# A change to a kernel

A Trainium2 kernel in raw Bass. Each change is traced through the code before it is run; then its result is given, and at the end why.

## The inputs

From the reference program:

~~~python
D_MODEL = 1024
BATCH = 1
SEQ = 256
DEPTH = 2
GRID_W = 64
N_META = 16
HEAD_DIM = 64
N_Q_HEADS = D_MODEL // HEAD_DIM
N_KV_HEADS = 4
GROUP = N_Q_HEADS // N_KV_HEADS
QKV_WIDTH = (N_Q_HEADS + 2 * N_KV_HEADS) * HEAD_DIM
Q_BLOCK = 128
ROPE_AXIS = HEAD_DIM // 2
ROPE_THETA = 10000.0
D_RNN = D_MODEL
N_RG_BLOCKS = 4
RG_BW = D_RNN // N_RG_BLOCKS
CONV_W = 4
CONV_LEFT = 2
RG_C = 8.0
D_FF = 2816
N_ATTN = (DEPTH + 1) // 2
N_REC = DEPTH // 2
NORM_EPS = 1e-6
kernel_name = "hybrid_gqa_rglru_macaron_encoder"
_drawn_inputs = setup_inputs
def setup_inputs(seed: int = 0) -> dict:
    key = jax.random.key(seed)
    ks = jax.random.split(key, 20)
    nrm = lambda k, shape, fan_in: jax.random.normal(k, shape, jnp.float32) * (fan_in ** -0.5)
    a0 = jax.random.uniform(ks[14], (N_REC, 2, D_RNN), jnp.float32, 0.9, 0.999)
    return {
        "x": jax.random.normal(ks[0], (BATCH, SEQ, D_MODEL), jnp.float32),
        "meta_tokens": jax.random.normal(ks[1], (N_META, D_MODEL), jnp.float32),
        "norm_gains": 1.0 + 0.05 * jax.random.normal(ks[2], (DEPTH, 6, D_MODEL), jnp.float32),
        "ffn_w_in": nrm(ks[3], (DEPTH, 2, D_MODEL, 2 * D_FF), D_MODEL),
        "ffn_w_out": nrm(ks[4], (DEPTH, 2, D_FF, D_MODEL), D_FF),
        "attn_w_qkv": nrm(ks[5], (N_ATTN, D_MODEL, QKV_WIDTH), D_MODEL),
        "attn_q_gain": 1.0 + 0.05 * jax.random.normal(ks[6], (N_ATTN, HEAD_DIM), jnp.float32),
        "attn_k_gain": 1.0 + 0.05 * jax.random.normal(ks[7], (N_ATTN, HEAD_DIM), jnp.float32),
        "attn_w_o": nrm(ks[8], (N_ATTN, N_Q_HEADS * HEAD_DIM, D_MODEL), N_Q_HEADS * HEAD_DIM),
        "rec_w_in": nrm(ks[9], (N_REC, D_MODEL, 2 * D_RNN), D_MODEL),
        "rec_conv_w": nrm(ks[10], (N_REC, CONV_W, D_RNN), CONV_W),
        "rec_conv_b": 0.01 * jax.random.normal(ks[11], (N_REC, D_RNN), jnp.float32),
        "rec_gate_w": nrm(ks[12], (N_REC, 2, 2, N_RG_BLOCKS, RG_BW, RG_BW), RG_BW),
        "rec_gate_b": 0.01 * jax.random.normal(ks[13], (N_REC, 2, 2, D_RNN), jnp.float32),
        "rec_lambda": jnp.log(a0) - jnp.log1p(-a0),
        "rec_w_out": nrm(ks[15], (N_REC, D_RNN, D_MODEL), D_RNN),
    }
def setup_inputs(seed=0):
    import zlib
    import numpy as np
    out = dict(_drawn_inputs(seed))
    spreads = {}
    factors = {'rec_conv_b': 4.296, 'rec_gate_b': 34.252}
    for name, (base, spread) in spreads.items():
        noise = np.random.default_rng([zlib.crc32(name.encode()), seed]).standard_normal(out[name].shape)
        drawn = base * np.exp(spread * noise) if base else spread * noise
        out[name] = __import__('jax').numpy.asarray(drawn.astype(out[name].dtype))
    for name, factor in factors.items():
        out[name] = (out[name] * factor).astype(out[name].dtype)
    return out
~~~

## The kernel

This version passes the check below. Parts that the changes do not touch are left out, as marked.

~~~python
from contextlib import ExitStack
import numpy as np
import concourse.bass as bass
from concourse import mybir
ALU = mybir.AluOpType
ACT = mybir.ActivationFunctionType
F32 = mybir.dt.float32
F32R = mybir.dt.float32r
AX_X = mybir.AxisListType.X
P = 128
D = 1024
KC = D // P
SEQ = 256
META = 16
L = SEQ + META
FF = 2816
FC = FF // P
HD = 64
NKV = 4
GROUP = 4
QT_N = D // P
KT_N = NKV * HD // P
QKT = KT_N + QT_N
# ... lines 24 to 29 left out
WEIGHT_SLOTS = 4
UNIT_TILES = 16
OUT_K = (6, 6, 5, 5)
TOK = [(0, P), (P, P), (2 * P, L - 2 * P)]
KT = 96
KTOK = [0, KT, L - KT]
OVERLAP = 2 * KT - KTOK[2]
FFN_IN_UNITS = FC
FFN_OUT_UNITS = 4 * len(OUT_K)
FFN_UNITS = FFN_IN_UNITS + FFN_OUT_UNITS
U_QKV = FFN_UNITS
U_WO = U_QKV + 6
U_FFN = [0, U_WO + 4, U_WO + 4 + FFN_UNITS, 0]
# ... lines 43 to 45 left out
U_FFN[3] = U_ROUT + 4
# ... lines 47 to 64 left out
    plan, last = [], {0: 0, 1: 0, 2: 0}
# ... lines 66 to 113 left out
def build(nc, x, meta, gains, ffn_in, ffn_out, w_qkv, q_gain, k_gain, w_o, rec_in, conv_w, conv_b,
          gate_w, gate_b, lam, rec_out, consts, out):
    ctx = ExitStack()
    with ctx:
# ... lines 118 to 122 left out
        with nc.sbuf_tensor("rout_x", [P, 2, KC * L], F32) as rout_x:
            pass
        xh, xl = sb("xh", [P, KC, L], F32R), sb("xl", [P, KC, L], F32R)
        raw = sb("raw", [P, WEIGHT_SLOTS, UNIT_TILES * P])
        with nc.sbuf_tensor("rout_w", [P, 2, WEIGHT_SLOTS, UNIT_TILES * P], F32) as rout_w:
            pass
        wh = sb("wh", [P, WEIGHT_SLOTS, UNIT_TILES * P], F32R)
        wl = sb("wl", [P, WEIGHT_SLOTS, UNIT_TILES * P], F32R)
# ... lines 131 to 142 left out
        rc_pre = sb("rc_pre", [KT, 3])
# ... lines 144 to 155 left out
        qg = sb("qg", [P, 2])
# ... lines 157 to 160 left out
        with nc.sbuf_tensor("ah", [P, FC, L], F32R) as ah, nc.sbuf_tensor("al", [P, FC, L], F32R) as al:
            pass
        with nc.sbuf_tensor("tok_in", [P, 3, D], F32) as tok_in, nc.sbuf_tensor("vrow", [96, 2, P], F32) as vrow:
            pass
        with nc.sbuf_tensor("qt", [P, QT_N, L], F32) as qt, nc.sbuf_tensor("kd", [P, NKV, L], F32) as kd, \
                nc.sbuf_tensor("vt", [KT, 3, NKV * HD], F32) as vt, nc.sbuf_tensor("pt", [KT, 2, 3, GROUP, L], F32) as pt:
            pass
        with nc.sbuf_tensor("xc", [P, NB, 2, L], F32) as xc, nc.sbuf_tensor("gr", [P, BLOCKS_HELD, 2, 2, L], F32) as gr, \
                nc.sbuf_tensor("gi", [P, BLOCKS_HELD, 2, 2, L], F32) as gi, nc.sbuf_tensor("gw", [P, BLOCKS_HELD, 2, 2, L], F32) as gw:
# ... lines 170 to 172 left out
                nc.psum_tensor("weighed", [P, 512], F32) as weighed, nc.psum_tensor("score_even", [P, 2, 512], F32) as score_even:
            pass
# ... lines 175 to 181 stand in the diff
        head_mean_w = cst[:, C_BONES:C_BONES + 2]
        mean_w = cst[:, C_ONES:C_ONES + 1]
        cos = cst[:, C_COS:C_COS + L]
        sin = cst[:, C_SIN:C_SIN + L]
        qp, qs, qn, qc = tmp[:, 0:2, :], tmp[:, 2:4, :], tmp[:, 4:6, :], tmp[:, 6:8, :]
        gp, sl, up, aa = qp, qs, qn, qc
# ... lines 188 to 196 left out
        wh_ready, w_ready, out_unit_used = sem("wh_ready"), sem("w_ready"), sem("out_unit_used")
# ... lines 198 to 206 left out
        qk_done, q_squared, q_gained, q_sum, q_step, q_root, q_rot, q_cos, q_sin, q_roped, q_spread, q_final = (sem(n) for n in (
            "qk_done", "q_squared", "q_gained", "q_sum", "q_step", "q_root", "q_rot", "q_cos", "q_sin", "q_roped", "q_spread", "q_final"))
        v_done, rsq_ready, v_ready, k_dup = (sem(n) for n in ("v_done", "rsq_ready", "v_ready", "k_dup"))
# ... lines 210 to 222 left out
        norm_q_sum, norm_q_root, norm_q_ready, shift_ready = (sem(n) for n in ("norm_q_sum", "norm_q_root", "norm_q_ready", "shift_ready"))
# ... lines 224 to 232 left out
        def slot(u):
            return u % WEIGHT_SLOTS
# ... lines 235 to 241 left out
        X_OF_FFN = (0, 2, 3, 5)
# ... lines 243 to 258 left out
        def _(sp):
# ... lines 260 to 264 left out
            def ffn(n):
                u0 = U_FFN[n]
# ... lines 267 to 288 left out
            def last_out(vout):
                sp.wait_ge(pv_done, 2 * NKV)
                sp.wait_ge(xr_done, KC)
                sp.dma_start(last_gain, gains[1, 5:6, :].broadcast_to([P, D])).then_inc(s_gain, 16)
                for half in range(2):
                    for j, kn in enumerate(LAST_K):
                        u = U_LAST + len(LAST_K) * half + j
                        sp.wait_ge(w_ready, u - WEIGHT_SLOTS + 1)
                        dst = raw[:, slot(u), 0:kn * 512].rearrange("p (k c) -> p k c", k=kn)
                        sp.dma_start(dst, vout[:, 4 * j:4 * j + kn, 512 * half:512 * half + 512]).then_inc(landed[slot(u)], 16)
            def vectors():
# ... lines 300 to 303 left out
                for row, gain in ((V_QG, q_gain), (V_KG, k_gain)):
                    sp.dma_start(vrow[row:row + 1, 1, :].rearrange("a (n p) -> a n p", n=2),
                                 gain.rearrange("(a b p) -> a b p", a=1, b=1).broadcast_to([1, 2, HD])).then_inc(s_vec, 16)
                sp.dma_start(cst[:, C_ROT:C_N], consts[:, C_ROT:C_N]).then_inc(s_rope, 16)
            sp.dma_start(tok_in[0:L - 2 * P, 2, :], x[2 * P - META:SEQ, :]).then_inc(s_xin, 16)
            sp.dma_start(tok_in[META:P, 0, :], x[0:P - META, :]).then_inc(s_xin, 16)
# ... lines 310 to 316 stand in the diff
                load(U_WO + j, 0, KC, v[:, :, 256 * j:256 * j + 256])
            ffn(1)
            ffn(2)
            v = rec_in.rearrange("(k p) c -> p k c", p=P)
            for j, what in enumerate(REC_ORDER):
# ... lines 322 to 324 left out
                else:
                    sp.wait_ge(w_ready, u - WEIGHT_SLOTS + 1)
                if what[0] == "g":
                    dst = raw[:, slot(u), :].rearrange("p (g k c) -> p g k c", g=4, k=2)
                    for g in range(4):
                        sp.dma_start(dst[:, g], gate_w[g // 2, g % 2, n].rearrange("(k p) c -> p k c", p=P)).then_inc(landed[slot(u)], 16)
                else:
                    c0 = (D if what[0] == "x" else 0) + 256 * n
                    dst = raw[:, slot(u), :].rearrange("p (k c) -> p k c", k=KC)
                    sp.dma_start(dst, v[:, :, c0:c0 + 256]).then_inc(landed[slot(u)], 16)
# ... lines 335 to 338 left out
            def next_input(j, col):
                u = U_FFN[3] + j
                sp.dma_start(raw[:, slot(u), :].rearrange("p (k c) -> p k c", k=KC), vin[:, :, col:col + 256]).then_inc(landed[slot(u)], 16)
# ... lines 342 to 346 left out
            sp.wait_ge(w_ready, U_REC + REC_ORDER.index("e2") + 1)
# ... lines 348 to 350 left out
            sp.wait_ge(w_ready, U_REC + REC_ORDER.index("e3") + 1)
# ... lines 352 to 356 left out
            for t in range(2):
                for half in range(2):
                    cols = slice(D // 2 * half, D // 2 * (half + 1))
# ... lines 360 to 363 left out
        def _(pe):
            def product(dst, u, tile, mh, ml, first, last):
                a = wh[:, slot(u), tile * P:(tile + 1) * P]
                b = wl[:, slot(u), tile * P:(tile + 1) * P]
                pe.matmul(dst, b, mh, start=first, stop=False)
                pe.matmul(dst, a, ml, start=False, stop=False)
                return pe.matmul(dst, a, mh, start=False, stop=last)
# ... lines 371 to 387 stand in the diff
                if done is not None and k == KC - 1:
                    for product_done in last:
                        product_done.then_inc(done, 1)
                return last
            def first_tiles(tiles):
                for k in range(KC):
                    if k % 4 == 0:
                        pe.wait_ge(w_ready if k else w_half, 1)
                    pe.wait_ge(xh_ready, k + 1)
                    for dst, u, m in tiles:
                        a, b = (v[:, slot(u), (2 * k + m) * P:(2 * k + m + 1) * P] for v in (wh, wl))
                        pe.matmul(dst, b, xh[:, k, :], start=k == 0, stop=False)
# ... lines 400 to 411 left out
            def mean_of_h(n):
                pe.wait_ge(hacc_step, 8 * n + 8)
                for c, a in enumerate(KTOK):
                    last = pe.matmul(SUM_PRE[0:KT, SC + c:SC + c + 1], hacc[:, a:a + KT], mean_w, start=True, stop=True)
                last.then_inc(pre_sum, 1)
            def spread_r(n):
                pe.wait_ge(rc_ready, n + 1)
                spread(SUM_PRE, rc_pre).then_inc(r_spread, 1)
            def ffn(n):
                u0, f0, x0, t0, pj = U_FFN[n], n * FC, X_OF_FFN[n] * KC, FFN_T0[n], X_OF_FFN[n]
                tiles = [[(bank[ffn_banks(m)[part]][:, t0:L], u0 + part, m) for m in range(2)] for part in range(2)]
                if n == 0:
                    first_tiles(tiles[0])
                for step in ([tiles[0] + tiles[1]] if n else tiles[1:]):
                    for k in range(KC):
                        if k == 0 and n == 0:
                            pe.wait_ge(w_half, 2)
                        elif k == (0 if n else 4):
                            pe.wait_ge(w_ready, step[-1][1] + 1)
# ... lines 431 to 437 stand in the diff
                def mtile(u, it, m, banks, f, before):
                    if before is not None:
                        pe.wait_ge(up_scaled, before + 1 + WEIGHT_SLOTS * it)
                    for part in range(2):
                        if m == 0:
                            pe.wait_ge(w_ready, u + 1 + part + WEIGHT_SLOTS * it)
# ... lines 444 to 450 stand in the diff
                    for j in range(2):
                        m = 2 * p + j
                        before = {2: None, 3: f0, 4: f0 + 1}.get(m, f0 + m - 2)
                        mtile(u0 + 2 * p, it, j, ffn_banks(m), f0 + m, before)
# ... lines 455 to 473 left out
                def group(g, it, banks, check):
                    k0 = 0
                    for j, kn in enumerate(OUT_K):
                        pe.wait_ge(w_ready, v0 + 4 * g + j + 1 + WEIGHT_SLOTS * it)
                        for m in range(2):
                            if check and j == 0:
                                pe.wait_ge(mg_ready, 8 * pj + 2 * g + m - 1 + 2 * it)
                            for k in range(kn):
                                if g == 0 and m == 0:
                                    pe.wait_ge(a_ready, f0 + k0 + k + 1)
# ... lines 484 to 535 left out
            def last_out(f0):
                def rows(half, t, j, k):
                    f, u = 4 * j + k, U_LAST + len(LAST_K) * half + j
                    if half == 0 and t == 0:
                        pe.wait_ge(a_ready, f0 + f + 1)
# ... lines 541 to 547 left out
                for half in range(2):
                    for j in range(n - 1 - half):
                        pe.wait_ge(w_ready, U_LAST + n * half + j + 1)
# ... lines 551 to 554 left out
                    pe.wait_ge(w_ready, U_LAST + n * half + n)
# ... lines 556 to 558 left out
                                last = rows(half, t, j, k)
                        last.then_inc(y_done, 1)
# ... lines 561 to 572 stand in the diff
                    dst = SUM_PRE[:, SC + 3:SC + 8]
                    for half in range(2):
                        pe.matmul(dst[:, 2 * half:2 * half + 2], hacc[:, P * half:P * half + P], mean_w.broadcast_to([P, 2]), start=True, stop=True)
                    for g in range(GROUP):
                        last = pe.matmul(dst[32 * g:32 * g + 32, 4:5], hacc[:, L - 32:L], mean_w, start=True, stop=True)
                    last.then_inc(norm_q_sum, 1)
                def head_means(t):
                    pe.wait_ge(q_squared, t + 1)
                    if t:
                        pe.wait_ge(q_step, 3 * t - 2)
                    if t < KT_N:
                        for c, a in enumerate(KTOK):
                            last = pe.matmul(QSUM[0:KT, 2 * c:2 * c + 2], qs[:, t % 2, a:a + KT], head_mean_w, start=True, stop=True)
                    else:
                        for half in range(2):
                            pe.matmul(QSUM[:, 2 * half:2 * half + 2], qs[:, t % 2, P * half:P * half + P], head_mean_w, start=True, stop=True)
                        for e in range(2):
                            o = HD * (t % 2) + 32 * e
                            last = pe.matmul(QSUM[o:o + 32, 4:5], qs[:, t % 2, L - 32:L], head_mean_w[:, e:e + 1], start=True, stop=True)
                    last.then_inc(q_sum, 1)
                def rotate(t):
                    pe.wait_ge(q_gained, t + 1)
                    if t:
                        pe.wait_ge(q_sin, t)
                    pe.matmul(ROTB[:, 0:L // 2], rotm, qp[:, t % 2, 0:L // 2], start=True, stop=True)
                    pe.matmul(ROTB[:, L // 2:L], rotm, qp[:, t % 2, L // 2:L], start=True, stop=True).then_inc(q_rot, 1)
                def spread_scale(t):
                    pe.wait_ge(q_step, 3 * t + 3)
                    if t:
                        pe.wait_ge(q_final, t)
                    spread(QSCALE, hs[:, t].rearrange("p c g -> p (c g)"), 2).then_inc(q_spread, 1)
                def scores(s):
                    j, q = divmod(s, STEPS_S)
                    if s >= 2:
                        pe.wait_ge(p_exp, first_tile(s - 1))
                    dst = SCORE[s % 2]
                    if q == 0:
                        pe.wait_ge(q_roped, KT_N + 2 * j + 2)
                        for g in range(GROUP):
                            o = HD * (g % 2)
                            last = pe.matmul(dst[32 * g:32 * g + 32, 0, 0:L], qt[o:o + HD, 2 * j + g // 2, L - 32:L],
                                             kd[o:o + HD, j, :], start=True, stop=True)
                    else:
                        j, i, half = pair_of(s)
                        for keys in (slice(0, L // 2), slice(L // 2, L)):
                            for e in range(2):
                                o = HD * e
                                last = pe.matmul(dst[:, e, keys], qt[o:o + HD, 2 * j + i, P * half:P * half + P],
                                                 kd[o:o + HD, j, keys], start=True, stop=True)
                    last.then_inc(s_done, 1)
                def turn(s):
                    for i, (e, b, placed) in enumerate(TURN[s]):
# ... lines 625 to 627 left out
                        for c, k0 in enumerate(KTOK):
                            last = pe.transpose(flipped[0:KT, b, P * c:P * c + P], prow[:, 2 * (s % 2) + e, k0:k0 + KT], ident)
                        last.then_inc(t_done, 1)
                def weigh(s):
# ... lines 632 to 635 left out
                    cols = slice(P, L) if half else slice(0, P)
                    for c in range(3):
                        for e in range(2):
                            last = pe.matmul(weighed[HD * e:HD * e + HD, cols], vt[:, c, HD * j:HD * j + HD],
                                             pt[:, j % 2, c, 2 * i + e, cols], start=c == 0, stop=c == 2, skip_group_check=True)
# ... lines 641 to 689 stand in the diff
                weigh(STEPS - 1)
            def begin_wo(k0, k1):
                pe.wait_ge(w_ready, U_WO + 1)
                if k0 == 0:
                    pe.wait_ge(p_exp, first_tile(STEPS - 1))
                for k in range(k0, k1):
                    pe.wait_ge(o_ready, k + 1)
                    for m in range(2):
                        product(bank[PROJ_BANKS[1][0][m]][:, 0:L], U_WO, 2 * k + m, xh[:, k, :], xl[:, k, :], k == 0, False)
            def exact(dst, w, x, first, last):
                n = x.shape[-1] // 2
                for half in range(2):
                    cols = slice(half * n, half * n + n)
                    done = pe.matmul(dst[:, cols], w, x[:, cols], start=first and half == 0, stop=last, skip_group_check=True)
                return done
            def recurrent():
                t0 = PROJ_T0[4]
                banks_read = {"x3": (xr_scaled, 4), "e0": (xr_scaled, 6), "e1": (xr_scaled, 8), "e2": (e_scaled, 2), "e3": (e_scaled, 4)}
                pe.wait_ge(w_ready, U_REC + 2)
# ... lines 709 to 714 left out
                for j, what in enumerate(REC_ORDER[2:], 2):
                    n, u = int(what[1]), U_REC + j
                    if what[0] == "g":
                        if n == 0:
                            keep_warm(4, bank[6])
                        pe.wait_ge(landed[slot(u)], landed_at[u])
# ... lines 721 to 784 left out
        def _(act):
            def high(u, it, kn=KC, freed=None, units=1):
                act.wait_ge(landed[slot(u)], landed_at[u] + 16 * it)
                if freed is not None:
                    act.wait_ge(*freed)
                act.activation(wh[:, slot(u), 0:kn * 256], raw[:, slot(u), 0:kn * 256], ACT.Copy).then_inc(wh_ready, units)
# ... lines 791 to 833 left out
            def ffn(n, after):
                u0, f0, t0, pj = U_FFN[n], n * FC, FFN_T0[n], X_OF_FFN[n]
# ... lines 836 to 905 left out
            def copy_h(i):
                t, half = divmod(i, 2)
                act.wait_ge(h_turned, i + 1)
                act.activation(h_tok[:, t, 512 * half:512 * half + 512], bank[6][:, :], ACT.Copy).then_inc(h_turned_copied, 1)
            def last_out():
# ... lines 911 to 913 left out
                def squares(half, t):
# ... lines 915 to 917 left out
                    act.activation(junk, last_bank(half, t)[:, :], ACT.Square, accum_out=ysq[:, t, half:half + 1]).then_inc(y_squared, 1)
# ... lines 919 to 923 left out
                for t in range(2):
# ... lines 925 to 927 left out
                    act.activation(yrt[:, t, 1:2], ysq[:, t, 1:2], ACT.Sqrt, scale=4.0 / D, bias=yrt[:, t, 0:1]).then_inc(y_root, 1)
            def projection(pj, u0):
                for g in range(4):
                    square_tile(pj, 2 * g, PROJ_BANKS[pj][g][0])
                    square_tile(pj, 2 * g + 1, PROJ_BANKS[pj][g][1])
                    if g < 3:
                        high(u0 + g + 4, 0)
                root_of_projection(pj)
            def attention():
                def squared(t):
# ... lines 938 to 949 stand in the diff
                        v = hs[:, t].rearrange("p c g -> p (c g)")
                    else:
                        a, n = factor_columns(t)
                        v = hq[:, a:a + n]
                    act.activation(v, v, ACT.Sqrt, bias=EPS).then_inc(q_root, 1)
# ... lines 955 to 974 stand in the diff
                    if s >= 2:
                        act.wait_ge(t_done, first_tile(s - 1))
                    for e, a in enumerate(range(first_tile(s), first_tile(s + 1))):
                        act.activation(prow[:, 2 * (s % 2) + e, :], SCORE[s % 2][:, e, 0:L], ACT.Exp,
                                       scale=hq[:, factor_column(a):factor_column(a) + 1], bias=shift[:, a:a + 1],
                                       accum_out=rsum[:, a:a + 1]).then_inc(p_exp, 1)
                def place(s):
                    j, q = divmod(s, STEPS_S)
                    act.wait_ge(t_done, first_tile(s + 1))
                    if q == 0:
                        if j >= 2:
                            act.wait_ge(pv_done, 2 * j - 2)
                        src = flipped[0:KT, TURN[s][0][1], 0:3 * P].rearrange("p (c g q) -> p c g q", c=3, g=GROUP)[:, :, :, 16:32]
                        act.activation(pt[:, j % 2, :, :, 2 * P:L], src, ACT.Copy).then_inc(pt_ready, 1)
                    else:
                        j, i, half = pair_of(s)
                        b0, b1 = sorted(b for e, b, placed in TURN[s])
                        src = flipped[0:KT, b0:b1 + 1, 0:3 * P].rearrange("p g (c q) -> p g c q", c=3)
                        dst = pt[:, j % 2, :, 2 * i:2 * i + 2, P * half:P * half + P].rearrange("p c g q -> p g c q")
                        act.activation(dst, src, ACT.Copy).then_inc(pt_ready, 1)
                exponents(0)
# ... lines 996 to 1001 stand in the diff
            def recurrent():
                def unit_high(what, freed, units):
                    high(U_REC + REC_ORDER.index(what), 0, KC, freed, units)
# ... lines 1005 to 1013 left out
                def tangents(n):
# ... lines 1015 to 1017 left out
                    for d in range(2):
                        for i in range(2):
                            act.activation(gw[:, n % BLOCKS_HELD, d, i, :], gr[:, n % BLOCKS_HELD, d, i, :], ACT.Tanh,
                                           scale=c4[:, d, 2 * n + i:2 * n + i + 1]).then_inc(tanh_done, 1)
                def exponents(n):
                    act.wait_ge(tanh_done, 4 * n + 4)
                    for d in range(2):
                        for i in range(2):
                            v = gr[:, n % BLOCKS_HELD, d, i, :]
                            act.activation(v, v, ACT.Exp, scale=c8[:, d, 2 * n + i:2 * n + i + 1]).then_inc(exp_done, 1)
                def input_scale(n):
                    for d in range(2):
                        act.wait_ge(rec_step, 4 * n + 2 * d + 2)
                        v = gw[:, n % BLOCKS_HELD, d]
                        act.activation(v, v, ACT.Sqrt, scale=-1.0).then_inc(root_done, 1)
# ... lines 1033 to 1071 left out
            def recurrent_out():
                t0 = PROJ_T0[4]
                for m in range(KC):
# ... lines 1075 to 1077 left out
                    act.activation(sqb[:, m % 2, t0:L], rout_dst(m), ACT.Square).then_inc(sq_ready, 1)
                    act.activation(mg[:, m, t0:L], rout_dst(m), ACT.Copy, scale=vec_a[:, g:g + 1]).then_inc(mg_ready, 1)
# ... lines 1080 to 1087 left out
            def high_half(u, i):
                act.wait_ge(landed[slot(u)], landed_at[u])
                cols = slice(i * KC * P, (i + 1) * KC * P)
                act.activation(wh[:, slot(u), cols], raw[:, slot(u), cols], ACT.Copy).then_inc(wh_ready if i else wh_half, 1)
# ... lines 1092 to 1099 left out
            high_half(1, 0)
            high_half(1, 1)
# ... lines 1102 to 1110 stand in the diff
            attention()
            projection(1, U_WO)
            make_x(2)
            high(U_WO + 3 + 4, 0)
            ffn(1, True)
            make_x(3)
            high(U_FFN[1] + FFN_UNITS + 3, 0)
# ... lines 1118 to 1125 left out
        def _(dve):
            def low(u, it, kn=KC, units=1):
                dve.wait_ge(wh_ready, u + 1 + WEIGHT_SLOTS * it)
                w = raw[:, slot(u), 0:kn * 256]
                dve.tensor_tensor(wl[:, slot(u), 0:kn * 256], w, wh[:, slot(u), 0:kn * 256].bitcast(F32), ALU.subtract).then_inc(w_ready, units)
            def low_x(n, c):
# ... lines 1132 to 1134 left out
                dve.scalar_tensor_tensor(xl[:, c, t0:L], h[:, c, t0:L], vec_a[:, g:g + 1], xh[:, c, t0:L].bitcast(F32),
                                         ALU.mult, ALU.subtract).then_inc(x_ready, 1)
            def rc_of_h(n):
# ... lines 1138 to 1144 stand in the diff
            def add_squares(pj, m, it=0):
                t0 = PROJ_T0[pj]
# ... lines 1147 to 1149 left out
            def clear_sum():
                dve.memset(acc[:, :], 0.0).then_inc(acc_step, 2)
            def residual(pj):
# ... lines 1153 to 1157 left out
                def scale(c):
# ... lines 1159 to 1162 left out
                for c in range(KC):
                    scale(c)
                    add(c)
                    if c >= 1:
                        low_x(n, c - 1)
# ... lines 1168 to 1173 stand in the diff
                    dve.tensor_copy(vec_b[:, :], bank[6][:, 0:VB]).then_inc(vec_ready, 1)
                def scaled(m, it=0):
                    banks = ffn_banks(m)
                    b = m % 2
                    dve.wait_ge(gu_done, f0 + m + 1 + 4 * it)
                    if f0 + m >= 2:
                        dve.wait_ge(silu_done, f0 + m - 1 + 4 * it)
                    dve.tensor_tensor(gp[:, b, t0:L], bank[banks[0]][:, t0:L], r[:, t0:L], ALU.mult).then_inc(gate_scaled, 1)
                    dve.tensor_tensor(up[:, b, t0:L], bank[banks[1]][:, t0:L], r[:, t0:L], ALU.mult).then_inc(up_scaled, 1)
                def hidden(m, it=0):
                    b = m % 2
                    dve.wait_ge(silu_done, f0 + m + 1 + 4 * it)
                    dve.wait_ge(up_scaled, f0 + m + 1 + 4 * it)
                    if f0 + m >= 2:
                        dve.wait_ge(ah_ready, f0 + m - 1 + 4 * it)
                    dve.tensor_tensor(aa[:, b, t0:L], sl[:, b, t0:L], up[:, b, t0:L], ALU.mult).then_inc(a_full, 1)
                def tile_low(m, it=0):
                    b = m % 2
                    dve.wait_ge(ah_ready, f0 + m + 1 + 4 * it)
# ... lines 1193 to 1276 left out
            def attention():
                def head_root_in(t):
                    dve.wait_ge(q_sum, t + 1)
                    if t < KT_N:
                        dve.tensor_tensor(hs[:, t], QSUM[0:KT, 0:6].rearrange("p (c g) -> p c g", g=2),
                                          rsq[:, :].rearrange("p (c o) -> p c o", o=1).broadcast_to([KT, 3, 2]), ALU.mult).then_inc(q_step, 1)
                    else:
                        a, n = factor_columns(t)
                        dve.tensor_tensor(hq[:, a:a + n], QSUM[:, 0:n], rsq_q[:, 0:n], ALU.mult).then_inc(q_step, 1)
                def head_factor(t):
                    dve.wait_ge(q_root, t + 1)
                    if t < KT_N:
                        dve.reciprocal(hs[:, t], hs[:, t]).then_inc(q_step, 1)
                        dve.wait_ge(q_step, 3 * t + 2)
                        dve.tensor_tensor(hs[:, t], hs[:, t], rc_pre[:, :].rearrange("p (c o) -> p c o", o=1).broadcast_to([KT, 3, 2]),
                                          ALU.mult).then_inc(q_step, 1)
                    else:
                        a, n = factor_columns(t)
                        dve.reciprocal(hq[:, a:a + n], hq[:, a:a + n]).then_inc(q_step, 1)
                        dve.wait_ge(q_step, 3 * t + 2)
                        dve.tensor_tensor(hq[:, a:a + n], hq[:, a:a + n], rc_q[:, 0:n], ALU.mult).then_inc(q_step, 1)
                def times_sin(t):
                    dve.wait_ge(q_rot, t + 1)
                    if t >= 2:
                        dve.wait_ge(q_roped, t - 1)
                    dve.tensor_tensor(pad[:, t % 2, 0:L], ROTB[:, 0:L], sin, ALU.mult).then_inc(q_sin, 1)
                def final(t):
                    dve.wait_ge(q_roped, t + 1)
                    dve.wait_ge(q_spread, t + 1)
                    dve.tensor_tensor(kd[:, 2 * t, :], qn[:, t, :], QSCALE[:, 0:L], ALU.mult)
                    dve.tensor_tensor(kd[:, 2 * t + 1, :], qn[:, t, :], QSCALE[:, 0:L], ALU.mult).then_inc(q_final, 1)
# ... lines 1308 to 1341 stand in the diff
                    dve.tensor_reduce(nmax[:, a:a + n], SCORE[s % 2][:, 0:n, 0:L], AX_X, ALU.max, negate=True).then_inc(nmax_ready, 1)
                def shifted(s):
# ... lines 1344 to 1356 left out
                def out_split(pair):
                    dve.wait_ge(pv_done, pair + 1)
                    dve.tensor_copy(xh[:, pair, :], weighed[:, 0:L]).then_inc(oh_ready, 1)
                    dve.wait_ge(oh_ready, pair + 1)
                    dve.tensor_tensor(xl[:, pair, :], weighed[:, 0:L], xh[:, pair, :].bitcast(F32), ALU.subtract).then_inc(o_ready, 1)
                maximum(0)
                shifted(0)
                head_root_in(QKT - 1)
                times_sin(QKT - 1)
# ... lines 1366 to 1373 stand in the diff
                            out_split(2 * j + i)
                    if s + 2 < STEPS:
                        maximum(s + 2)
                        shifted(s + 2)
                out_split(2 * NKV - 1)
                low(U_WO + 3, 0)
            def recurrent():
# ... lines 1381 to 1416 left out
                def scans(n):
                    for d in range(2):
# ... lines 1419 to 1422 left out
                        for i in range(2):
                            a_, b_, o_ = (v[:, n % BLOCKS_HELD, d, i, :] for v in (gr, gi, gw))
# ... lines 1425 to 1430 stand in the diff
                unit_low("x3", 2)
                x_scaled(1)
# ... lines 1433 to 1456 left out
                s, t = slice(2 * last, 2 * last + 2), slice(PROJ_T0[4], L)
# ... lines 1458 to 1462 left out
                low(U_FFN[3], 0, KC, 5)
                low(U_FFN[3] + 1, 0)
            def recurrent_out():
                for m in range(6):
# ... lines 1467 to 1473 stand in the diff
                    steps[0] += 1
                    ins.then_inc(lam_v, 1)
# ... lines 1476 to 1495 left out
            def low_half(u, i):
# ... lines 1497 to 1499 left out
                last.then_inc(w_ready if i else w_half, 1)
            def copy_h(c):
                dve.wait_ge(x_trans, c + 1)
                dve.tensor_copy(h[:, c, :], bank[4 + c % 4][:, 0:L]).then_inc(h_ready, 1)
            copy_h(0)
            dve.wait_ge(vecs_t, 1)
            dve.tensor_copy(vec_a[:, :], bank[3][:, 0:96]).then_inc(vec_ready, 1)
# ... lines 1507 to 1517 left out
            dve.tensor_scalar(vec_h[:, :], vec_a[:, :], 0.5, None, ALU.mult).then_inc(vec_ready, 1)
# ... lines 1519 to 1539 stand in the diff
            def sum_squares(n):
                t0 = PROJ_T0[n - 1] if n else 0
# ... lines 1542 to 1552 left out
            def rotary():
                def times_cos(t):
                    pool.wait_ge(q_gained, t + 1)
                    if t >= 2:
                        pool.wait_ge(q_roped, t - 1)
                    pool.tensor_tensor(qc[:, t % 2, :], qp[:, t % 2, :], cos, ALU.mult).then_inc(q_cos, 1)
# ... lines 1559 to 1564 left out
                for t in range(QKT):
                    times_cos(t)
                    if t == KT_N + 3:
                        pool.wait_ge(q_final, KT_N)
                        pool.dma_start(kd[HD:P, 0:NKV:2, :], kd[0:HD, 0:NKV:2, :]).then_inc(k_dup, 16)
                        pool.dma_start(kd[0:HD, 1:NKV:2, :], kd[HD:P, 1:NKV:2, :]).then_inc(k_dup, 16)
# ... lines 1571 to 1623 left out
~~~

## The check

Each version is built for the chip and then run in the instruction-level simulator with its race detector on. The run must end, and the outputs must be finite and agree with the reference within bounds. A version can fail by a data race, a semaphore race, a deadlock, NaN or inf, wrong values, a read of memory that it has not written, or a refusal by the build. The simulator fills memory that was never written with NaN and refuses most reads of bytes that still belong to an earlier tile. The race detector takes semaphore waits and drains, with what follows from them, as order. Queue order serves between TensorE's matmuls and transposes, except in the row-tile case below; on another engine it does not order a compute instruction's write after an earlier compute instruction's read, whatever the distance. It also counts as data races, when nothing orders them, two engines on one PSUM bank and 32-partition quadrant, reads included; two matmuls from different row tiles of one tiling mode into one bank and quadrant; and two Pool instructions in which different Q7 cores both read or both write the same 16 partitions, the cores being counted from each operand's start partition. A wait on an engine's compute instruction covers its earlier compute instructions. Most reads of SBUF or PSUM bytes last written under another tensor's name are refused, padding included.

## Change 1, to the kernel above

~~~diff
--- before.py
+++ after.py
@@ -175,7 +175,12 @@
         bank = [ctx.enter_context(nc.psum_tensor(f"bank{i}", [P, 512], F32)) for i in range(8)]
         SUM_POST, SUM_PRE = bank[6], bank[7]
         SC = 384
-        QSUM, ROTB, QSCALE = bank[5], bank[3], bank[4]
+        QSUM, ROTB, QSCALE = bank[5], bank[3], bank[6]
+        U_VAL = U_QKV + 5
+        def qk_bank(t):
+            return {2: bank[2], 3: bank[4]}.get(t, bank[t % 2])
+        def value_part(c):
+            return bank[4][0:KT, 0:256] if c == 2 else bank[2][0:KT, 256 * c:256 * c + 256]
         SCORE = (score_even, score_odd)
         ident = cst[:, C_ID:C_ID + P]
         rotm = cst[:, C_ROT:C_ROT + P]
@@ -310,7 +315,7 @@
             sp.dma_start(tok_in[:, 1, :], x[P - META:2 * P - META, :]).then_inc(s_xin, 16)
             ffn(0)
             v = w_qkv.rearrange("(k p) c -> p k c", p=P)
-            for j, c0 in enumerate((1024, 1280, 0, 256, 512, 768)):
+            for j, c0 in enumerate((1024, 0, 256, 512, 768, 1280)):
                 load(U_QKV + j, 0, KC, v[:, :, c0:c0 + 256])
             v = w_o.rearrange("(k p) c -> p k c", p=P)
             for j in range(4):
@@ -371,17 +376,12 @@
             def keep_warm(products, dst):
                 for _ in range(products):
                     pe.matmul(dst[:, 0:P], ident, ident, start=True, stop=True)
-            def chunk(tiles, k, norm, t0, values=None, done=None):
+            def chunk(tiles, k, norm, t0, done=None):
                 pe.wait_ge(xh_ready, KC * norm + k + 1)
                 for dst, u, tile in tiles:
                     a, b = (v[:, slot(u), tile * P:(tile + 1) * P] for v in (wh, wl))
                     pe.matmul(dst, b, xh[:, k, t0:L], start=k == 0, stop=False)
                     pe.matmul(dst, a, xh[:, k, t0:L], start=False, stop=False)
-                if values is not None:
-                    x, wv_h, wv_l, parts = values
-                    for dst, a in parts:
-                        pe.matmul(dst, x[:, k, a:a + KT], wv_l, start=k == 0, stop=False)
-                        pe.matmul(dst, x[:, k, a:a + KT], wv_h, start=False, stop=False)
                 pe.wait_ge(x_ready, KC * norm + k + 1)
                 last = [pe.matmul(dst, wh[:, slot(u), tile * P:(tile + 1) * P], xl[:, k, t0:L], start=False, stop=k == KC - 1)
                         for dst, u, tile in tiles]
@@ -431,7 +431,8 @@
                         last = chunk([(dst, u, 2 * k + m) for dst, u, m in step], k, X_OF_FFN[n], t0)
                 for m in range(2):
                     last[-2 + m].then_inc(gu_done, 1)
-                mean_of_h(X_OF_FFN[n])
+                if n:
+                    mean_of_h(X_OF_FFN[n])
                 if n == 0:
                     pe.wait_ge(s_vec, 16 * 6)
                     pe.transpose(bank[6][:, 0:VB], vrow[0:VB, 1, :], ident[0:VB, 0:VB]).then_inc(vecs_t, 1)
@@ -444,7 +445,9 @@
                         for k in range(KC):
                             last = product(bank[banks[part]][:, t0:L], u + part, 2 * k + m,
                                            xh[:, k, t0:L], xl[:, k, t0:L], k == 0, k == KC - 1)
-                            if f == f0 + 2 and part == 0 and k == 3:
+                            if n == 0 and f == f0 + 2 and part == 0 and k == 7:
+                                mean_of_h(0)
+                            if f == f0 + 2 and (part, k) == ((0, 3) if n else (1, 6)):
                                 spread_r(X_OF_FFN[n])
                     last.then_inc(gu_done, 1)
                 def pair(p, it):
@@ -561,12 +564,7 @@
             def attention():
                 pe.wait_ge(w_ready, U_QKV + 2)
                 for k in range(KC):
-                    values = [(bank[2 + c][0:KT, 0:NKV * HD], a) for c, a in enumerate(KTOK)]
-                    wv_h, wv_l = (v[:, slot(U_QKV + 1), k * 256:(k + 1) * 256] for v in (wh, wl))
-                    chunk([(bank[m][:, 0:L], U_QKV, 2 * k + m) for m in range(KT_N)], k, 1, 0, (xh, wv_h, wv_l, values), qk_done)
-                    for dst, a in values:
-                        last = pe.matmul(dst, xl[:, k, a:a + KT], wv_h, start=False, stop=k == KC - 1)
-                last.then_inc(v_done, 1)
+                    chunk([(qk_bank(t)[:, 0:L], U_QKV + t // 2, 2 * k + t % 2) for t in range(4)], k, 1, 0, qk_done)
                 mean_of_h(1)
                 def norm_for_queries():
                     pe.wait_ge(pre_root, 2)
@@ -641,49 +639,72 @@
                     if half:
                         last.then_inc(pv_done, 1)
                 pe.wait_ge(s_rope, 16)
-                for t in range(KT_N, QKT):
+                def mean_and_rotation(t):
+                    head_means(t)
+                    rotate(t)
+                def values(c, k):
+                    dst, x = value_part(c), slice(KTOK[c], KTOK[c] + KT)
+                    wv_h, wv_l = (v[:, slot(U_VAL), k * 256:(k + 1) * 256] for v in (wh, wl))
+                    pe.matmul(dst, xh[:, k, x], wv_l, start=k == 0 and c != 1, stop=False, skip_group_check=True)
+                    pe.matmul(dst, xh[:, k, x], wv_h, start=False, stop=False, skip_group_check=True)
+                    return pe.matmul(dst, xl[:, k, x], wv_h, start=False, stop=k == KC - 1, skip_group_check=True)
+                for t in range(4, QKT):
                     if t % 2 == 0:
-                        pe.wait_ge(w_ready, U_QKV + 2 + (t - KT_N) // 2 + 1)
-                    pe.wait_ge(q_gained, t - 1)
+                        pe.wait_ge(w_ready, U_QKV + t // 2 + 1)
+                    pe.wait_ge(q_gained, t - 3 if t < 6 else t - 1)
                     for k in range(KC):
-                        last = product(bank[t % 2][:, 0:L], U_QKV + 2 + (t - KT_N) // 2, 2 * k + t % 2,
+                        last = product(qk_bank(t)[:, 0:L], U_QKV + t // 2, 2 * k + t % 2,
                                        xh[:, k, :], xl[:, k, :], k == 0, k == KC - 1)
                         if k == KC - 1:
                             last.then_inc(qk_done, 1)
-                        if (t, k) == (KT_N, 3):
-                            norm_for_queries()
-                        if (t, k) == (KT_N, 5):
-                            head_means(0)
-                            pe.wait_ge(v_ready, 3)
-                            rotate(0)
-                        if (t, k) == (KT_N, 7):
-                            head_means(1)
-                        if (t, k) == (KT_N + 1, 0):
-                            rotate(1)
-                        if (t, k) == (KT_N + 1, 3):
-                            spread_scale(0)
-                        if (t, k) == (KT_N + 1, 7):
-                            spread_scale(1)
-                        if t > KT_N and k == (5 if t == KT_N + 1 else 3):
-                            head_means(t - 1)
-                            rotate(t - 1)
-                        if t == QKT - 1 and k == 5:
+                        if t == 4:
+                            if k == 3:
+                                mean_and_rotation(0)
+                            if k == 5:
+                                norm_for_queries()
+                            if k == 7:
+                                mean_and_rotation(1)
+                        if t == 5:
+                            if k == 2:
+                                spread_scale(0)
+                            if k == 3:
+                                mean_and_rotation(2)
+                            if k == 6:
+                                spread_scale(1)
+                            if k == 7:
+                                mean_and_rotation(3)
+                        if t == 6:
+                            if k == 2:
+                                mean_and_rotation(4)
+                            if k == 6:
+                                mean_and_rotation(5)
+                        if t > 6 and k == 3:
+                            mean_and_rotation(t - 1)
+                        if t == QKT - 1 and k == 6:
                             pe.wait_ge(k_dup, 32)
                             scores(0)
-                head_means(QKT - 1)
-                rotate(QKT - 1)
-                pe.wait_ge(q_gained, QKT)
-                scores(1)
-                pe.wait_ge(v_ready, 4)
+                pe.wait_ge(w_ready, U_VAL + 1)
+                for c in range(3):
+                    for k in range(KC):
+                        last = values(c, k)
+                        if (c, k) == (0, 4):
+                            mean_and_rotation(QKT - 1)
+                        if (c, k) == (0, 7):
+                            pe.wait_ge(q_gained, QKT)
+                            scores(1)
+                    last.then_inc(v_done, 1)
                 for s in range(STEPS):
                     if s + 2 < STEPS:
                         scores(s + 2)
                     if s == 0:
                         pe.wait_ge(q_step, 3 * QKT - 2)
                         pe.wait_ge(q_sin, QKT)
+                        pe.wait_ge(v_ready, 2)
                     if s >= STEPS - 2:
                         begin_wo(3 * (s - STEPS + 2), 3 * (s - STEPS + 2) + 3)
                     turn(s)
+                    if s == 0:
+                        pe.wait_ge(v_ready, 4)
                     if s >= 1 and (s - 1) % STEPS_S:
                         weigh(s - 1)
                 begin_wo(6, 7)
@@ -938,12 +959,12 @@
                     act.wait_ge(qk_done, t + 1)
                     if t >= 2:
                         act.wait_ge(q_sum, t - 1)
-                    act.activation(qs[:, t % 2, :], bank[t % 2][:, 0:L], ACT.Square).then_inc(q_squared, 1)
+                    act.activation(qs[:, t % 2, :], qk_bank(t)[:, 0:L], ACT.Square).then_inc(q_squared, 1)
                     if t >= 2:
                         act.wait_ge(q_rot, t - 1)
                         act.wait_ge(q_cos, t - 1)
                     g = 1 if t < KT_N else 0
-                    act.activation(qp[:, t % 2, :], bank[t % 2][:, 0:L], ACT.Copy, scale=qg[:, g:g + 1]).then_inc(q_gained, 1)
+                    act.activation(qp[:, t % 2, :], qk_bank(t)[:, 0:L], ACT.Copy, scale=qg[:, g:g + 1]).then_inc(q_gained, 1)
                 def root(t):
                     act.wait_ge(q_step, 3 * t + 1)
                     if t < KT_N:
@@ -955,20 +976,30 @@
                 squared(0)
                 squared(1)
                 root_of_h(1)
-                act.wait_ge(v_done, 1)
-                high(U_QKV + 4, 0)
+                high(U_QKV + 4, 0, KC, (qk_done, 4))
                 act.wait_ge(norm_q_sum, 1)
                 act.activation(rc_q[:, :], SUM_PRE[:, SC + 3:SC + 8], ACT.Sqrt, bias=EPS).then_inc(norm_q_root, 1)
                 root(0)
+                squared(2)
                 root(1)
-                squared(KT_N)
-                high(U_QKV + 5, 0)
-                for t in range(KT_N + 1, QKT):
-                    root(t - 1)
-                    squared(t)
-                    if t % 2 and t < QKT - 1:
-                        high(U_QKV + 2 + (t - KT_N) // 2 + 4, 0)
-                root(QKT - 1)
+                squared(3)
+                high(U_QKV + 5, 0, KC, (qk_done, 4))
+                root(2)
+                squared(4)
+                root(3)
+                squared(5)
+                high(U_WO, 0, KC, (qk_done, 6))
+                root(4)
+                squared(6)
+                root(5)
+                root(6)
+                squared(7)
+                high(U_WO + 1, 0, KC, (qk_done, 8))
+                root(7)
+                squared(8)
+                root(8)
+                squared(9)
+                root(9)
                 load_table(ACT.Exp)
                 def exponents(s):
                     act.wait_ge(shift_ready, s + 1)
@@ -996,6 +1027,8 @@
                 for s in range(STEPS):
                     if s + 1 < STEPS:
                         exponents(s + 1)
+                    if s == 0:
+                        high(U_WO + 2, 0, KC, (qk_done, 10))
                     place(s)
                 high(U_WO + 3, 0)
                 load_table(ACT.Sqrt)
@@ -1102,9 +1135,9 @@
             h_square(0, 0)
             h_square(0, 1)
             high(2, 0)
+            high(3, 0)
             for c in range(2, KC):
                 h_square(0, c)
-            high(3, 0)
             ffn(0, True)
             make_x(1)
             high(U_FFN[0] + FFN_UNITS + 3, 0)
@@ -1138,7 +1171,6 @@
                 dve.wait_ge(pre_root, n + 1)
                 dve.reciprocal(rc_pre[:, :], rc_pre[:, :]).then_inc(rc_ready, 1)
             def r_of_h(n):
-                rc_of_h(n)
                 dve.wait_ge(r_spread, n + 1 if n == 0 else n)
                 dve.tensor_copy(r[:, :], SUM_PRE[:, 0:L]).then_inc(r_ready, 1)
                 dve.wait_ge(r_ready, n + 1 if n == 0 else n)
@@ -1168,6 +1200,10 @@
                 low_x(n, KC - 1)
             def ffn(n, after):
                 u0, f0, t0, pj = U_FFN[n], n * FC, FFN_T0[n], X_OF_FFN[n]
+                rc_of_h(X_OF_FFN[n])
+                if n:
+                    low(u0 + 3, 0)
+                    clear_sum()
                 r_of_h(X_OF_FFN[n])
                 if n == 0:
                     dve.wait_ge(vecs_t, 2)
@@ -1308,34 +1344,30 @@
                 rc_of_h(1)
                 dve.wait_ge(rc_ready, 2)
                 dve.tensor_tensor(rsq[:, :], rc_pre[:, :], rc_pre[:, :], ALU.mult).then_inc(rsq_ready, 1)
-                dve.wait_ge(v_done, 1)
-                for c in range(3):
-                    dve.tensor_scalar(vt[:, c, :], bank[2 + c][0:KT, 0:NKV * HD], rc_pre[:, c:c + 1], None, ALU.mult).then_inc(v_ready, 1)
-                dve.wait_ge(v_ready, 3)
-                dve.memset(vt[0:OVERLAP, 2, :], 0.0).then_inc(v_ready, 1)
+                low(U_QKV + 3, 0)
                 dve.wait_ge(norm_q_root, 1)
                 dve.reciprocal(rc_q[:, :], rc_q[:, :]).then_inc(norm_q_ready, 1)
                 dve.wait_ge(norm_q_ready, 1)
                 dve.tensor_tensor(rsq_q[:, :], rc_q[:, :], rc_q[:, :], ALU.mult).then_inc(norm_q_ready, 1)
                 dve.wait_ge(rsq_ready, 1)
-                for t in range(KT_N):
+                dve.wait_ge(norm_q_ready, 2)
+                for t in range(QKT - 1):
                     head_root_in(t)
                     times_sin(t)
                     head_factor(t)
-                final(0)
-                dve.wait_ge(norm_q_ready, 2)
-                for t in range(KT_N, QKT - 1):
-                    head_root_in(t)
-                    times_sin(t)
-                    head_factor(t)
-                    if t < KT_N + 4:
-                        low(U_QKV + 4 + t - KT_N, 0)
-                    if t == KT_N:
+                    if t == 1:
+                        final(0)
+                    if t == 2:
                         final(1)
-                    if t == KT_N + 4:
-                        clear_sum()
-                    if t == QKT - 3:
-                        low(U_WO + 2, 0)
+                    if t == 3:
+                        low(U_QKV + 4, 0)
+                    if t == 5:
+                        low(U_QKV + 5, 0)
+                    if t in (6, 7):
+                        low(U_WO + t - 6, 0)
+                def value(c):
+                    dve.wait_ge(v_done, max(c + 1, 2))
+                    dve.tensor_scalar(vt[:, c, :], value_part(c), rc_pre[:, c:c + 1], None, ALU.mult).then_inc(v_ready, 1)
                 def maximum(s):
                     a, n = first_tile(s), first_tile(s + 1) - first_tile(s)
                     dve.wait_ge(s_done, s + 1)
@@ -1366,8 +1398,17 @@
                 head_factor(QKT - 1)
                 maximum(1)
                 shifted(1)
+                value(0)
+                value(1)
                 for s in range(STEPS):
                     normalise(s)
+                    if s == 0:
+                        value(2)
+                        dve.wait_ge(v_ready, 3)
+                        dve.memset(vt[0:OVERLAP, 2, :], 0.0).then_inc(v_ready, 1)
+                    if s == 10:
+                        low(U_WO + 2, 0)
+                        clear_sum()
                     if s >= 2 and (s - 2) % STEPS_S:
                         j, i, half = pair_of(s - 2)
                         if half:
@@ -1425,6 +1466,7 @@
                             if d:
                                 a_, b_, o_ = a_[:, ::-1], b_[:, ::-1], o_[:, ::-1]
                             dve.tensor_tensor_scan(o_, a_, b_, 0.0, ALU.mult, ALU.add).then_inc(scan_done, 1)
+                rc_of_h(4)
                 r_of_h(4)
                 x_scaled(0)
                 conv(0)
@@ -1467,7 +1509,6 @@
                     add_squares(4, m)
                 residual(4)
                 low(U_FFN[3] + 2, 0)
-                low(U_FFN[3] + 3, 0)
             def softplus():
                 steps = [0]
                 def link(ins):
@@ -1519,21 +1560,15 @@
             low(2, 0)
             low(3, 0)
             ffn(0, True)
-            low(U_FFN[0] + FFN_UNITS + 3, 0)
             attention()
             projection(1, U_WO)
-            low(U_WO + 3 + 4, 0)
-            clear_sum()
             ffn(1, True)
-            low(U_FFN[1] + FFN_UNITS + 3, 0)
-            clear_sum()
             ffn(2, True)
             clear_sum()
             dve.memset(pad[:, :, 0:CONVL], 0.0).then_inc(pad_zero, 1)
             dve.memset(pad[:, :, CONVL + L:], 0.0).then_inc(pad_zero, 1)
             recurrent()
             recurrent_out()
-            clear_sum()
             ffn(3, False)
         @block.gpsimd
         def _(pool):
~~~

### Trace

1. Hunks in order.
 - Banks: QSCALE moves from bank 4 to bank 6. `qk_bank` gives tiles 2 and 3 banks 2 and 4, the rest `t % 2`. `value_part` puts c=0,1 in the halves of bank 2 and c=2 in bank 4.
 - SP: the values become the last QKV unit.
 - PE `chunk`: loses the values. ffn: mean and spread move for n=0.
 - PE attention: four tiles in chunks, new interleaving, values last, v_done 1 to 3, split v_ready waits.
 - ACT: `squared` banks, order of `high`, high(3) earlier.
 - DVE: `rc_of_h` split from `r_of_h`; `low` and `clear_sum` moved into ffn; attention loop merged; `value(c)`; low(U_WO+2) and clear_sum at s==10.

2. Units. FFN_UNITS = 22+16 = 38, so U_QKV=38, U_VAL=43, U_WO=44. SP loads 38 = columns 1024 (keys), 39..42 = queries, 43 = 1280 (values). Tile t uses `U_QKV + t // 2`: tiles 0,1 in 38, tiles 2,3 in 39, tiles 8,9 in 42. `values` uses slot 43%4=3. The data match.

3. Is any slot overwritten early?
 - high(42), slot 2, replaces 38: waits qk_done 4, raised by the four last chunk matmuls.
 - high(43) replaces 39: qk_done 4. high(44) replaces 40 (tiles 4,5): 6. high(45) replaces 41: 8. high(46) replaces 42: 10.
 - high(47) replaces 43 with no freed argument, but ACT has by then passed `place`, which waits t_done, raised by PE after all the values.
 - Each `low` waits wh_ready, so wl follows the same order. DVE issues low 41, 42 (t=3), 43 (t=5), 44, 45 (t=6,7), 46 (s=10), 47: w_ready counts units in order.

4. Start of attention, for a cycle. PE waits w_ready 40, runs the chunks, mean_of_h(1), then t=4 needs w_ready 41, from low(40) before attention. At k=3, head_means(0) and rotate(0) need only `squared(0)`. At k=5, `norm_for_queries` needs pre_root 2, which ACT gives after squared(1). DVE waits norm_q_ready 2 before head_root_in(0); that needs norm_q_sum from k=5. At k=7, head_means(1) waits q_step 1 and rotate(1) q_sin 1, both reachable after k=5. No cycle.

5. t=5. k=2 spread_scale(0) waits q_step 3: root(0) is ACT's next item. k=3 tile 2: q_squared 3 from squared(2), whose q_sum 1 and q_rot 1 are past; q_step 4 = head_root_in(1), q_sum 2 from (4,7). k=6 spread_scale(1): q_step 6 by root(1), and q_final 1 by final(0), which needs q_spread 1 from k=2. k=7 tile 3: q_step 7 = head_root_in(2), after final(0). Then final(1) needs q_spread 2 from k=6. It closes.

6. Middle trips. t=6 waits w_ready 42 (low(41), early) and q_gained 5. Its k=2 waits q_step 10 = head_root_in(3), with q_sum 4 from (5,7). Its k=6 waits q_step 13: head_root_in(4) follows root(3) and low(42). t=7, k=3: q_squared 7, reached after high(44) (load needs w_ready 41) and root(4). t=8 needs w_ready 43 (low(42)). Its k=3 needs squared(7), behind root(5) and root(6); root(6) needs head_root_in(6), q_sum 7 from (7,3). t=9, k=3 needs squared(8), behind high(45) (load w_ready 42) and root(7), with q_sum 8 from (8,3). Every wait points back.

7. t=9, k=6: k_dup 32 needs q_final 2; final(1) comes at DVE t=2. Values wait w_ready 44 = low(43) at t=5. (c,k)=(0,4) needs squared(9), behind root(8), q_step 25, q_sum 9 from (9,3). DVE then has maximum(0) (s_done 1), head_root_in(9), maximum(1), where scores(1) at (0,7) waits only q_gained 10. No cycle.

8. Does bank 6 as QSCALE meet another user? score_even, the last tensor of the aliasing group, presumably lies on banks 6 and 7. scores(0) waits k_dup 32, which follows both finals, the last QSCALE reads. spread_scale(1) waits q_final 1. SUM_POST's earlier reads lie in or before the residual, ahead of its last low_x, which makes the x_ready that the chunks wait for. It closes as far as printed.

9. Banks 2 and 4. The values write bank 2 after rotate(2)'s q_gained 3 and bank 4 after rotate(3)'s q_gained 4, so ACT has read the query tiles. Tiles 4 and 5 wait q_gained 1 and 2, tile 6 waits 5, tile 7 waits 6: each is the previous user of its bank.

10. Is the c=1 half accumulated onto stale sums? `start=k == 0 and c != 1`: c=0,k=0 clears the bits over the whole 2 KiB bank in the quadrants written, as the Trainium skill's PSUM page states; 96 partitions are three quadrants for both parts. Columns 256:512 are not written until c=1,k=0, which finds clear bits and overwrites. No second start enters bank 2 while it runs: interleaved means, rotations and scores(1) go to banks 5, 3 and the score banks. c=2 starts its own bank 4. The sums are right.

11. DVE reads of values. `max(c + 1, 2)` makes value(0) wait until c=1 has left bank 2. value(2) waits v_done 3, after which PE leaves bank 4. Before turn(0), PE waits q_step 28, q_sin 10, v_ready 2; v_ready 4 comes after turn(0). Could turn(0) write bank 4 while value(2) reads it? TURN's slot and the aliasing order are in left-out lines; three slots (`{0: 0, 1: 0, 2: 0}`) with the first chosen for the lone tile would put it on bank 2, which v_ready 2 covers. No collision is shown.

12. DVE order there: value(0), value(1), normalise(0), value(2), memset. normalise(0) needs only exponents(0), so PE's v_ready 4 is reached. vt[0:16, 2] is zeroed after v_ready 3, OVERLAP = 192-176 = 16. The first weigh is s=1, after v_ready 4. rc_pre is still that of norm 1. xh and xl are read by the values late, but out_split(0) waits pv_done 1, raised later on PE. Good.

13. ffn(0). mean_of_h(0) at f=2, part 0, k=7; spread_r(0) at part 1, k=6. The m=2 tile has `before` None, so no wait on up_scaled, which would need r. Part 1 needs w_ready 4, from low(3), ahead of DVE's ffn(0). rc_of_h(0) then waits pre_root and r_of_h waits r_spread: reachable. high(3) moved earlier keeps wh_ready in order.

14. ffn(n>0). DVE does rc_of_h, low(u0+3), clear_sum, r_of_h. u0+3 is 51 for n=1, equal to the removed low(U_WO+7); likewise for n=2 and n=3, whose removed calls match. PE's chunks need only u0+2 and part 0 of m=2 needs u0+3, that is low(u0+2), done before; spread_r at (0,3) does not need low(u0+3). r_of_h(4) gets its own rc_of_h(4), and attention keeps rc_of_h(1). Each clear_sum with an add_squares after it still stands once between a residual and that add_squares: s=10 for projection(1), ffn for 1 and 2, the kept one before recurrent; the one in ffn(3) has no add_squares after it.

15. s==10 exists: four groups with one short step and four pair steps make STEPS 20. low(46) needs high(46), issued by ACT at s=0 after exponents(1) with load 46 on w_ready 43. begin_wo waits w_ready 45, met at t=6.

16. Weighing: no printed line gives a fault. The riskiest access is the transposes of turn(0) beside value(2)'s read of bank 4, closed by `pe.wait_ge(v_ready, 2)` and the later `v_ready, 4` if slot 0 comes first; next the shared bank 2, closed by `max(c + 1, 2)` and `c != 1`. The forecast is a pass.

Verdict before the run: it passes the check (chance of passing: 82 in 100).

### Result

The version passed the check. It also gave the right result on a Trainium2 chip.

## Why change 1 passed

A near version failed with a data race:

~~~text
PsumBankConflict: PSUM bank conflict (core 0): DVE READ(bank2) and the earlier PE WRITE(bank2) both use PSUM bank 2, partitions 0-31, and nothing orders them: the earlier instruction is PE instruction #2034 and engine DVE is only synchronized with PE instructions through #2010.
Prior Instruction I-2250 :  PE Matmult out=[dt.float32@bank2_set+256:[[512, 96], [1, 256]]] in=[dt.float32r@wh_set+7936:[[8192, 128], [1, 256]], dt.float32r@xl_set+2000:[[2176, 128], [1, 96]]] start_tensor_calc=False stop_tensor_calc=True tile_size=(128, 128) tile_position=(0, 0)  update:S[v_done]++1
[cut]
~~~

From that version to this one:

~~~diff
--- before.py
+++ after.py
@@ -1367,5 +1367,5 @@
                         low(U_WO + t - 6, 0)
                 def value(c):
-                    dve.wait_ge(v_done, c + 1)
+                    dve.wait_ge(v_done, max(c + 1, 2))
                     dve.tensor_scalar(vt[:, c, :], value_part(c), rc_pre[:, c:c + 1], None, ALU.mult).then_inc(v_ready, 1)
                 def maximum(s):
~~~

With the values moved last, `value_part` puts parts 0 and 1 in the two halves of bank 2. `v_done` rises after each part, so part 0's increment comes while the tensor engine is about to write columns 256 to 511 of the same bank. `dve.wait_ge(v_done, max(c + 1, 2))` holds `value(0)` until part 1 is complete.

The near version waited `c + 1`, that is 1. The message names the pair: a DVE read of bank2 against PE instruction #2034, which writes `bank2_set+256` and carries `v_done`++. Its `xl_set+2000` is 7 * 272 + 96, so it is part 1, k = 7. DVE was synchronized through #2010, and #2034 is the 24th instruction after it: part 1 is 8 values of k times 3 matmuls. The columns are disjoint, but the bank and partitions 0-31 are shared. The rule, stated in the check, the message and the Trainium skill's PSUM page, is bank by quadrant, not bytes. On a chip such a collision raises an error; the near version's chip behaviour is not run.

The flag `start=k == 0 and c != 1` also gives right sums in the shared bank: part 0's start clears the bits of the whole bank in the quadrants written, so part 1 overwrites at first. Part 0 is complete before part 1 begins, so a second start there would clear only bits that part 0 no longer needs. `value(2)` waits for `v_done` 3, its own last matmul.

The trace in hindsight. The forecast was right. Step 11 decided it, naming `max(c + 1, 2)` as what keeps `value(0)` off bank 2 until the second part is done; step 10 closed the accumulation. Step 8 placed the score tensor with "presumably", step 11 guessed the first transpose slot from `TURN`, step 12 took what `normalise(0)` waits for, and step 14 the `acc_step` totals, all from left-out lines. The pass settles, for the simulator, that no race or deadlock arises in those places; it does not confirm the guessed bank layout.

To carry over. When two results are packed into halves of one PSUM bank in the same quadrants with a completion count per half, check that a reader of the first half is ordered against every tensor-engine write to the second, by waiting for the last of them as here or by the tensor engine waiting for the reader, and that no start clears the bank's bits in a quadrant where another group is still accumulating.
